# A change to a kernel

A Trainium2 kernel in raw Bass. Each change is traced through the code before it is run; then its result is given, and at the end why.

## The inputs

From the reference program:

~~~python
D_MODEL = 1024
BATCH = 1
SEQ = 256
DEPTH = 2
DEC_BATCH = 8
DEC_SEQ = 4
PAST_LEN = 2048
PAGE_SIZE = 128
N_A_LAYERS = DEPTH // 2
N_B_LAYERS = DEPTH - N_A_LAYERS
N_DENSE = (DEPTH + 1) // 2
N_MOE = DEPTH // 2
CONV_WIDTH = 31
N_HEADS = 16
HEAD_DIM = 64
N_KV_HEADS = 4
GROUP = N_HEADS // N_KV_HEADS
BLOCK = 64
TOP_N = 16
WINDOW = 512
CMP_HIDDEN = 2 * HEAD_DIM
FORCE_SCORE = 1e4
Q_BLOCK = 32
N_BUCKETS = 32
MAX_EXACT = N_BUCKETS // 2
MAX_DISTANCE = 128
D_FF = 2816
N_EXPERTS = 8
TOP_K_EXPERTS = 2
D_FF_EXPERT = 2816
KV_SLOTS = 6
PAGED_SLOTS = 4
EPS = 1e-6
NEG = -1e30
TINY = 1e-30
kernel_name = "yoco_conformer_conv_nsa_decoder_step"
~~~

The reference program's inputs, by name, type and shape:

~~~text
x_prompt: float32 [1, 256, 1024]
x_sample: float32 [8, 4, 1024]
cache_kv: float32 [160, 128, 4, 4, 64]
state_win_kv: float32 [8, 512, 2, 4, 64]
state_conv: float32 [1, 8, 30, 1024]
page_table: int32 [8, 16]
norm_mix: float32 [2, 1024]
norm_ffn: float32 [2, 1024]
norm_kv: float32 [1024]
norm_final: float32 [1024]
conv_w_pw1: float32 [1, 1024, 2048]
conv_b_pw1: float32 [1, 2048]
conv_w_dw: float32 [1, 31, 1024]
conv_b_dw: float32 [1, 1024]
conv_ln_g: float32 [1, 1024]
conv_ln_b: float32 [1, 1024]
conv_w_pw2: float32 [1, 1024, 1024]
conv_b_pw2: float32 [1, 1024]
w_kv: float32 [1024, 1536]
cmp_pos: float32 [2, 64, 64]
cmp_w1: float32 [2, 4096, 128]
cmp_w2: float32 [2, 128, 64]
nsa_w_in: float32 [1, 1024, 1072]
nsa_w_out: float32 [1, 1024, 1024]
rel_bias: float32 [32, 16]
ffn_w_gate: float32 [1, 1024, 2816]
ffn_w_up: float32 [1, 1024, 2816]
ffn_w_down: float32 [1, 2816, 1024]
moe_w_router: float32 [1, 1024, 8]
moe_w_gate: float32 [1, 8, 1024, 2816]
moe_w_up: float32 [1, 8, 1024, 2816]
moe_w_down: float32 [1, 8, 2816, 1024]
~~~

## The kernel

This version passes the check below. Parts that the changes do not touch are left out, as marked.

~~~python
import math
from contextlib import ExitStack
import numpy as np
import concourse.bass as bass
from concourse import mybir
F32 = mybir.dt.float32
I32 = mybir.dt.int32
ALU = mybir.AluOpType
ACT = mybir.ActivationFunctionType
AXX = mybir.AxisListType.X
P = 128
D = 1024
KD = D // P
# ... lines 14 to 17 left out
PAST, PAGE, NPG, NPHYS = 2048, 128, 16, 160
CW = 31
NH, HD, NKV, G = 16, 64, 4, 4
KVC = NKV * HD
# ... lines 22 to 25 left out
NBK = 32
DFF, FC = 2816, 22
NE = 8
GC = 3 * NH
EPS, NEG, TINY, FORCE = 1e-6, -1e30, 1e-30, 1e4
PAIRS = NB // 2
# ... lines 32 to 37 stand in the diff
    nf = np.maximum(n, 1).astype(np.float32)
    large = 16 + (np.log(nf / 16) / math.log(128 / 16) * 16).astype(np.int32)
    return np.where(n < 16, n, np.minimum(large, NBK - 1))
def constants():
    c = {}
    c["ident"] = np.eye(P)
# ... lines 44 to 93 left out
def build(nc, a, out):
    ctx = ExitStack()
    with ctx:
        sem_names = {}
        def sem(name):
            if name not in sem_names:
                sem_names[name] = ctx.enter_context(nc.semaphore(name))
            return sem_names[name]
        base0 = ctx.enter_context(nc.sbuf_tensor("arena", [P, ARENA // 4], F32))
        cursor = [0]
# ... lines 104 to 112 left out
        def take(*shape, parts=P):
            off = cursor[0]
            cursor[0] += int(np.prod(shape))
            return view(off, *shape, parts=parts)
        ring = take(RING, SLOT)
# ... lines 118 to 122 left out
        ident = take(P)
# ... lines 124 to 163 left out
        cursor[0] = R1 + HD * P
# ... lines 165 to 168 left out
        cursor[0] = R1 + 2 * 32 * P
# ... lines 170 to 178 left out
        cursor[0] = CC
# ... lines 180 to 198 left out
        before = take(P)
        flip = take(P)
        earl8 = take(64)
        erow = take(NE)
        assert cursor[0] * 4 <= ARENA
        C1 = CC - 2900
        cursor[0] = C1
# ... lines 206 to 238 left out
        cursor[0] = VHI
# ... lines 240 to 248 left out
        sp = take(2, 4)
# ... lines 250 to 272 left out
        XeT = take(KD, P)
        He = take(FC, P)
        Ye = take(D)
        ee = take(2, 2, P)
# ... lines 277 to 280 left out
        lg = take(3, NE)
        pe8 = take(3, NE)
        rk8 = take(3, NE)
        m8 = take(3, 8)
        mk8 = take(3, NE)
        comb = take(3, NE)
        pfx = take(3, NE)
        far = take(2, 3, NE)
        pick = take(3, 2, NE)
        rid = take(3, 2)
        wgt = take(3, 2)
# ... lines 292 to 302 stand in the diff
        assert top_l0 + D <= C1
        sizes = dict(l0=top_l0, cmp=top_cmp, pa=top_pa, moe=top_moe)
        assert max(sizes.values()) * 4 <= ARENA, (sizes, ARENA // 4)
        ps = ctx.enter_context(nc.psum_tensor("ps", [P, 8, 512], F32))
        xg_dram = nc.dram_tensor("xg_scratch", [(3 * NE + 2) * P, D], F32, kind="Internal").ap()
        yg_dram = nc.dram_tensor("yg_scratch", [3 * NE * P, D], F32, kind="Internal").ap()
# ... lines 309 to 344 left out
        NPRE = len(plan)
        full = [sem(f"ring_full{s}") for s in range(RING)]
        counts, need = [0] * RING, []
# ... lines 348 to 351 left out
        per = [len(range(s, 33, RING)) for s in range(RING)]
        M0 = -(-NPRE // RING) * RING
        START = dict(pw1=0, ffn=8, down=30, kv=41, win=47, wout=51)
        assert START["wout"] + 4 == NPRE
        slot_used = sem("slot_used")
# ... lines 357 to 374 left out
        def shifted(src):
            row, rest = list(src.ap[0]), [list(x) for x in src.ap[1:]]
# ... lines 377 to 381 left out
        def kv_unit(eng, page, pr, u):
# ... lines 383 to 396 left out
            if kt < 4:
                for n, pg in enumerate(pages):
                    row = base0[:, k0 + n * KVC:k0 + (n + 1) * KVC]
# ... lines 400 to 408 left out
        def _(sp):
            def weights(g0, g1):
                for g in range(g0, g1):
                    if g >= RING:
                        sp.wait_ge(slot_used, g - RING + 1)
                    s = g % RING
                    for dst, src in plan[g](ring[:, s, :]):
                        sp.dma_start(dst, src).then_inc(full[s], 16)
            def page(at):
                return sp.value_load(pagesI[0:1, bass.ds(at, 1) if not isinstance(at, int) else slice(at, at + 1)],
                                     min_val=0, max_val=NPHYS - 1)
            sp.dma_start(pagesI, a["page_table"].rearrange("b n -> (b n)").unsqueeze(0)).then_inc(sem("pt_in"), 16)
            for t, (t0, n) in enumerate(TILES):
                src = a["x_prompt"][0, t0:t0 + n] if t < 2 else a["x_sample"].rearrange("b t d -> (b t) d")
                sp.dma_start(xnat[0:n, t, :], src).then_inc(sem("in_x"), 16)
            for j in range(2):
                sp.dma_start(scn[:, j, :], a["state_conv"][0, 4 * j:4 * j + 4].rearrange("b r d -> (b r) d"))\
                   .then_inc(sem("in_x"), 16)
            weights(0, 8)
            sp.wait_ge(sem("pt_in"), 16)
            pages = [page(NPG + n) for n in range(NPG)]
            sp.wait_ge(slot_used, 8)
            for n in range(NPG):
                cmp_page(sp, "cmp_inB", pageB, n, pages[n])
            with sp.Fori(1, NB // 2, 1) as j:
                for h, (name, dst) in enumerate([("cmp_inA", pageA), ("cmp_inB", pageB)]):
                    pages = [page(j * (2 * NPG) + (h * NPG + n)) for n in range(NPG)]
                    sp.wait_ge(sem("cmp_used"), j * 2 + (h - 1))
                    for n, pg in enumerate(pages):
                        cmp_page(sp, name, dst, n, pg)
            sp.wait_ge(sem("cmp_used"), NB - 1)
            for j in range(4):
                sp.dma_start(pw2w[:, j], a["conv_w_pw2"][0][:, j * 256:(j + 1) * 256].rearrange("(k p) n -> p k n", p=P))\
                  .then_inc(sem("pw2_in"), 16)
# ... lines 443 to 449 stand in the diff
            for j in range(2):
                sp.wait_ge(sem("s_unit"), 5 * (PAIRS - 1) + 4 + j)
                weights(START["wout"] + j, START["wout"] + j + 1)
# ... lines 453 to 459 stand in the diff
                    if k < 22:
                        w = a["moe_w_up" if k % 2 else "moe_w_gate"][0]
                        c0 = (k // 2) * 256
                        src = w[bass.ds(e, 1), :, c0:c0 + 256].rearrange("e (k p) n -> p (e k) n", p=P)
                        dst = slot.rearrange("p (k n) -> p k n", k=KD)
                    else:
                        r0 = (k - 22) * 2 * P
                        src = a["moe_w_down"][0][bass.ds(e, 1), r0:r0 + 2 * P, :].rearrange(
# ... lines 468 to 473 stand in the diff
            over = sp.value_load(flag[0:1, 0:1], min_val=0, max_val=1)
            with sp.If(over):
                with sp.Fori(1, 3, 1) as r:
                    with sp.Fori(0, NE, 1) as e:
                        experts(e, r * NE + e)
            for t, (t0, n) in enumerate(TILES):
                sp.wait_ge(sem("y_ready"), t + 1)
                dst = out["y_prompt"][0, t0:t0 + n] if t < 2 else out["y_sample"].rearrange("b t d -> (b t) d")
                sp.dma_start(dst, hN[0:n, t, :]).then_inc(sem("y_stored"), 16)
            sp.wait_ge(sem("y_stored"), 48)
        @block.gpsimd
        def _(gp):
            def page(at):
                return gp.value_load(pagesI[0:1, bass.ds(at, 1) if not isinstance(at, int) else slice(at, at + 1)],
                                     min_val=0, max_val=NPHYS - 1)
            gp.wait_ge(sem("pt_in"), 16)
            gp.wait_ge(sem("x_mm"), KD)
            pages = [page(n) for n in range(NPG)]
            for n, pg in enumerate(pages):
                cmp_page(gp, "cmp_in0", pageA, n, pg)
            gp.wait_ge(sem("pw1_ev"), 4)
            accS = acc[:, :, TP:T].rearrange("p c (b t) -> p c b t", b=NB)
            prod = tprod.rearrange("p c (b t) -> p c b t", b=NB)
            def per_channel(c0):
                return vec[:, c0:c0 + KD].unsqueeze(2).unsqueeze(3).to_broadcast([P, KD, NB, TS])
            nc.gpsimd.tensor_tensor(accS, fullS[:, :, :, 0:TS], per_channel(TAP), ALU.mult).then_inc(sem("tail_acc"), 1)
            gp.wait_ge(sem("tail_acc"), 1)
            nc.gpsimd.tensor_tensor(accS, accS, per_channel(BDW), ALU.add).then_inc(sem("tail_acc"), 1)
            for w in range(1, CW):
                gp.wait_ge(sem("tail_acc"), w + 1)
                nc.gpsimd.tensor_tensor(prod, fullS[:, :, :, w:w + TS], per_channel(TAP + 8 * w), ALU.mult)\
                  .then_inc(sem("tail_prod"), 1)
                gp.wait_ge(sem("tail_prod"), w)
                nc.gpsimd.tensor_tensor(accS, accS, prod, ALU.add).then_inc(sem("tail_acc"), 1)
            gp.wait_ge(sem("cmp_used"), NB)
            nc.gpsimd.tensor_copy(tail.rearrange("p c (b r) -> p c b r", b=NB), fullS[:, :, :, TS:])\
              .then_inc(sem("tail_ready"), 1)
            gp.wait_ge(sem("convout_ready"), 3)
            gp.dma_start(out["conv_prompt"][0, 0], convo[0:30, 0, :]).then_inc(sem("stored"), 16)
            for j in range(2):
                gp.dma_start(out["conv_sample"][0, 4 * j:4 * j + 4].rearrange("b r d -> (b r) d"),
                             convo[0:120, 1 + j, :]).then_inc(sem("stored"), 16)
            gp.wait_ge(sem("stored"), 48)
            nc.gpsimd.memset(zero, 0.0).then_inc(sem("zero_made"), 1)
            gp.wait_ge(sem("zero_made"), 1)
# ... lines 519 to 525 stand in the diff
            gp.wait_ge(sem("wout_done"), 1)
            gain = a["norm_final"]
            gp.dma_start(gam, bass.AP(tensor=gain.tensor, offset=gain.offset, ap=[[0, P], [1, D]])).then_inc(sem("gam_in"), 16)
            gp.wait_ge(sem("xg_zero"), 26 * 16)
            gp.wait_ge(sem("rid_ready"), 1)
            for t, (t0, n) in enumerate(TILES):
                gp.wait_ge(sem("xr_ev"), t + 1)
                for j in range(2):
                    gp.indirect_dma_start(out=xg_dram[:, :],
                                          out_offset=bass.IndirectOffsetOnAxis(ap=ridI[0:n, 2 * t + j:2 * t + j + 1], axis=0),
                                          in_=Xn[0:n, t, :], in_offset=None).then_inc(sem("xg_out"), 16)
            gp.wait_ge(sem("y_all"), 1)
            for t, (t0, n) in enumerate(TILES):
                for j in range(2):
                    gp.indirect_dma_start(out=Gs[0:n, t, j, :], out_offset=None, in_=yg_dram[:, :],
                                          in_offset=bass.IndirectOffsetOnAxis(ap=ridI[0:n, 2 * t + j:2 * t + j + 1], axis=0))\
                      .then_inc(sem(f"g_in{t}"), 16)
        @block.scalar
        def _(act):
            sc = nc.scalar
            link = Link(act, "act_chain")
            act.dma_start(ident, a["ident"]).then_inc(sem("in_ident"), 16)
# ... lines 548 to 550 left out
            for v, r0, n in rows:
                src = v.rearrange("(n p) -> n p", p=P) if len(v.shape) == 1 else v.rearrange("a (n p) -> (a n) p", p=P)
                act.dma_start(vrow[r0:r0 + n, 0, :], src).then_inc(sem("in_vec"), 16)
# ... lines 554 to 577 left out
            for u in range(4):
                act.wait_ge(slot_used, START["pw1"] + 2 * u + 2)
# ... lines 580 to 586 left out
            def hidden_out(b):
                act.wait_ge(sem("cmp_used"), b + 1)
                bk = 2 * (b % 2)
                sc.activation(hid, ps[:, bk:bk + 2, 0:P], ACT.Copy).then_inc(sem("hid_ev"), 1)
# ... lines 591 to 597 left out
            def blocks_out(b):
                act.wait_ge(sem("co_mm"), b + 1)
                sc.activation(kcT[:, :, b, :], ps[:, 5, 0:2 * NBLK].rearrange("p (a b) -> p a b", a=2), ACT.Copy)
                sc.activation(vc[:, b, :], ps[0:NBLK, 5, 256:256 + KVC], ACT.Copy).then_inc(sem("co_ev"), 1)
# ... lines 602 to 609 left out
            sc.activation(pbias, ps[:, 5, 254:256], ACT.Copy).then_inc(sem("pb_ready"), 1)
# ... lines 611 to 613 left out
            for b in range(1, NB - 1):
                hidden_out(b)
                if b == NB - 2:
                    act.wait_ge(sem("ln_sum"), 1)
                    sc.activation(rstd, ps[:, 6, 0:T], ACT.Copy, scale=1.0 / D).then_inc(sem("ln_mean"), 1)
# ... lines 619 to 649 left out
            def tails_out(j):
                act.wait_ge(sem("convo_mm"), j + 1)
                n, bk = (30 if j == 0 else 120), (2, 6, 2)[j]
                sc.activation(convo[0:n, j, :], ps[0:n, bk:bk + 2, :].rearrange("p a b -> p (a b)"), ACT.Copy)\
# ... lines 654 to 658 left out
            for u in range(11):
                act.wait_ge(slot_used, START["ffn"] + 2 * u + 2)
                if u >= 2:
                    act.wait_ge(sem("ffn_ev"), u - 1)
                bk = 4 * (u % 2)
                sc.activation(e0[:, u % 2], ps[:, bk:bk + 2, 0:T], ACT.Silu).then_inc(sem("ffn_exp"), 1)
# ... lines 665 to 670 stand in the diff
            act.wait_ge(sem("toe_ev"), 1)
            act.dma_start(toe_dram, toe).then_inc(sem("toe_out"), 16)
            act.wait_ge(sem("toe_out"), 16)
            skew = bass.AP(tensor=toe_dram.tensor, offset=0, ap=[[1, P], [TOE, NH], [1, 2 * P]])
            act.wait_ge(sem("stored"), 48)
            act.dma_start(Tflip, skew).then_inc(sem("toe_in"), 16)
            for j in range(6):
                act.wait_ge(slot_used, START["kv"] + j + 1)
                bk = 4 * (j % 2)
                sc.activation(kv[:, 0:2, j * KVC:(j + 1) * KVC], ps[:, bk:bk + 2, 0:KVC], ACT.Copy)
                for r in range(4):
                    c0 = j * KVC + r * HD
                    ins = sc.activation(kv[0:TSN, 2, c0:c0 + HD], ps[32 * r:32 * r + 32, bk + 2, 0:HD], ACT.Copy)
# ... lines 684 to 694 left out
            for s in range(2):
                act.wait_ge(sem("kt_mm"), s + 1)
                sc.activation(KT[:, s], ps[:, 4 + 2 * s:6 + 2 * s, 0:T], ACT.Copy).then_inc(sem("kt_ev"), 1)
# ... lines 698 to 702 left out
            for j in range(4):
                act.wait_ge(slot_used, START["win"] + j + 1)
# ... lines 705 to 718 left out
            sc.activation(part, ps[:, 0, 0:P], ACT.Copy).then_inc(sem("pch_ready"), 1)
            act.wait_ge(sem("pcmp_used"), 2)
            sc.activation(chid, ps[:, 1, 0:16], ACT.Silu, bias=pbias[:, 0:1])
            sc.activation(chidV, ps[:, 1, 16:32].rearrange("p (k n) -> p k n", k=NKV).unsqueeze(2).to_broadcast([P, NKV, NH, 4]),
                          ACT.Silu, bias=pbias[:, 1:2]).then_inc(sem("pch_ready"), 1)
# ... lines 724 to 734 left out
            def pa_turned(i):
                w, nk = i % 2, P * (i % 2 + 1)
                act.wait_ge(sem("pa_tr"), i + 2)
                sc.activation(PTp[:, w].rearrange("p (q i) c -> p q (i c)", q=2)[:, :, 0:2 * nk],
                              ps[:, 4:6, 0:2 * nk], ACT.Copy).then_inc(sem("pa_pt"), 1)
# ... lines 740 to 746 left out
            sc.activation(PTc, ps[0:64, 6, 0:2 * P].rearrange("p (a b) -> p a b", a=2), ACT.Copy).then_inc(sem("pa_pt"), 1)
# ... lines 748 to 791 left out
            for t, (t0, n) in enumerate(TILES):
                act.wait_ge(sem("hn_mm"), t + 1)
                bk = 2 * (t % 2)
                sc.activation(hN[0:n, t, :], ps[0:n, bk:bk + 2, :].rearrange("p a b -> p (a b)"), ACT.Copy)\
                  .then_inc(sem("hn_ev"), 1)
            def rows_in(n):
                act.wait_ge(sem("xt_mm"), n)
                sc.activation(XeT, ps[:, 0:2, :].rearrange("p a (b c) -> p (a b) c", c=P), ACT.Copy).then_inc(sem("xe_ev"), 1)
            def next_rows(n):
                act.dma_start(XeN, xg_dram[bass.ds(n * P, P), :] if not isinstance(n, int) else xg_dram[n * P:(n + 1) * P, :])\
                   .then_inc(sem("xe_in"), 16)
            act.wait_ge(sem("xg_out"), 6 * 16)
            next_rows(0)
            rows_in(1)
            next_rows(1)
            def experts(turn):
                for u in range(11):
                    v = turn * 11 + u
                    act.wait_ge(slot_used, turn * EPAD + (M0 + 2 * u + 2))
                    act.wait_ge(sem("gu_ev"), v + 1)
                    sc.activation(ee[:, u % 2], ps[:, 2 + u % 2, 0:2 * P], ACT.Silu).then_inc(sem("gu_exp"), 1)
# ... lines 813 to 832 stand in the diff
                sc.activation(Gs[0:n, t, 0, :], hN[0:n, t, :], ACT.Square, accum_out=ssq[0:n, t:t + 1])\
                  .then_inc(sem("fin_sq"), 1)
                act.wait_ge(sem("fin_sq"), t + 1)
                sc.activation(ssq[0:n, t:t + 1], ssq[0:n, t:t + 1], ACT.Sqrt, scale=1.0 / D, bias=eps[0:n, :])\
                  .then_inc(sem("fin_root"), 1)
# ... lines 838 to 840 left out
        def _(dve):
# ... lines 842 to 848 left out
            for c in range(KD):
                dve.wait_ge(sem("x_mm"), c + 1)
                link(v.tensor_copy(hT[:, c, :], ps[:, 1 + c % 4, 0:T]))
                v.tensor_tensor(acc[:, c, :], hT[:, c, :], hT[:, c, :], ALU.mult)\
# ... lines 853 to 857 left out
            def norm_tail(n):
                dve.wait_ge(sem("norm_root"), n + 1)
                link(v.reciprocal(rstd, rstd))
                for c in range(KD):
                    col = NORM[n] + c
                    v.scalar_tensor_tensor(out=xnT[:, c, :], in0=hT[:, c, :], scalar=vec[:, col:col + 1],
                                           in1=rstd, op0=ALU.mult, op1=ALU.mult).then_inc(sem("norm_out"), 1)
            def norm(n, sq):
                for c in (slice(0, KD // 2), slice(KD // 2, KD)):
                    v.tensor_tensor(sq[:, c, :], hT[:, c, :], hT[:, c, :], ALU.mult).then_inc(sem("norm_sq"), 1)
# ... lines 868 to 910 left out
            for c in halves:
                link(v.tensor_tensor(acc[:, c, :], acc[:, c, :], every, ALU.subtract))
                v.tensor_tensor(sqc[:, c, :], acc[:, c, :], acc[:, c, :], ALU.mult).then_inc(sem("ln_centred"), 1)
            dve.wait_ge(sem("ln_root"), 1)
            link(v.reciprocal(rstd, rstd))
            for c in halves:
                v.tensor_tensor(acc[:, c, :], acc[:, c, :], every, ALU.mult).then_inc(sem("ln_hat"), 1)
# ... lines 918 to 926 left out
            for u in range(11):
                dve.wait_ge(sem("ffn_exp"), u + 1)
                e, bk = e0[:, u % 2], 4 * (u % 2)
                v.tensor_tensor(Hf[:, 2 * u:2 * u + 2, :], e, ps[:, bk + 2:bk + 4, 0:T], ALU.mult)\
                 .then_inc(sem("ffn_ev"), 1)
            dve.wait_ge(slot_used, START["down"] + 11)
            link(v.tensor_tensor(hT, hT, ps[:, :, 0:T], ALU.add))
            dve.wait_ge(sem("in_att"), 25 * 16)
            v.memset(rel33[NBK:NBK + 1, :], NEG)
            v.tensor_tensor(RB.rearrange("p (b h t) -> p b h t", b=2, h=NH),
                            rel4.unsqueeze(1).unsqueeze(3).to_broadcast([P, 2, NH, 4]),
                            ownt.unsqueeze(1).unsqueeze(1).to_broadcast([P, 2, NH, 4]), ALU.mult)\
             .then_inc(sem("rb_ready"), 1)
            norm(2, acc)
            dve.wait_ge(sem("stored"), 48)
            for c in range(KD):
                ins = v.scalar_tensor_tensor(out=xnQ[:, c, :], in0=hT[:, c, :], scalar=vec[:, MIX1 + c:MIX1 + c + 1],
                                             in1=rstd, op0=ALU.mult, op1=ALU.mult)
            ins.then_inc(sem("xq_ready"), 1)
            for kvi in range(2):
# ... lines 947 to 953 stand in the diff
            link(v.tensor_scalar(mneg, maskc, -1.0, -NEG, ALU.add, ALU.mult))
            link(v.tensor_tensor(biasc, ps[:, 4, 0:8 * NH].rearrange("p (a b c) -> p a b c", a=2, b=4),
                                 mneg.unsqueeze(3).to_broadcast([P, 2, 4, NH]), ALU.add))
            v.memset(Qbd, 0.0).then_inc(sem("prep1"), 1)
            dve.wait_ge(sem("prep1"), 1)
            dve.wait_ge(sem("q_ev"), 4)
            qv = QT[:, :, TP:T].rearrange("p (a g) (b t) -> p a g b t", a=2, b=NB)
            for q in range(2):
                for pr in range(2):
                    s = slice(64 * q, 64 * q + 64)
# ... lines 964 to 966 left out
            for pr in range(PAIRS):
                dve.wait_ge(sem("gs_mm"), PAIRS)
                tmp = small[:, 16:64].rearrange("p (h b) -> p h b", h=NH)
                link(v.tensor_tensor(tmp, ps[:, 6, pr * GC:(pr + 1) * GC].rearrange("p (h b) -> p h b", h=NH),
                                     rowh.unsqueeze(2).to_broadcast([P, NH, 3]), ALU.mult))
                link(v.tensor_reduce(gateS[:, pr, :], tmp.rearrange("p h b -> p b h"), AXX, ALU.add))
# ... lines 973 to 981 left out
            def blocks_in():
# ... lines 983 to 986 left out
                v.tensor_tensor(Pc, Pc, mc.unsqueeze(3).to_broadcast([P, 2, NH, 4]), ALU.subtract)                 .then_inc(sem("pa_max"), 1)
            def blocks_out():
# ... lines 989 to 994 left out
                v.tensor_tensor(Pc, Pc, cs.unsqueeze(3).to_broadcast([P, 2, NH, 4]), ALU.mult).then_inc(sem("pa_p"), 1)
# ... lines 996 to 1000 left out
            def back(i):
# ... lines 1002 to 1006 left out
                gate = gateP[:, qt, :].rearrange("p (a q g n) -> p a q g n", a=2, q=2, n=3)[:, pr, :, g, 1:3]
                each = sp[:, w, :].rearrange("p (q b) -> p q b", q=2)
                link(v.tensor_tensor(each, each, gate, ALU.mult))
                v.tensor_tensor(Sp[:, w, :, :, 0:nk], Sp[:, w, :, :, 0:nk],
                                each.unsqueeze(3).to_broadcast([P, 2, 2, nk]), ALU.mult).then_inc(sem("pa_p"), 1)
# ... lines 1012 to 1030 left out
            def blocks(pr):
# ... lines 1032 to 1034 left out
                v.tensor_reduce(sm[:, 0:1], x, AXX, ALU.max, negate=True).then_inc(sem("sc_max"), 1)
# ... lines 1036 to 1038 left out
                v.tensor_scalar(Pcs, x, sm[:, 1:2], None, ALU.mult).then_inc(sem("pc_ready"), 1)
                dve.wait_ge(sem("pc_ready"), 2 * pr + 1)
                v.tensor_scalar(x, Pcs, gateS[:, pr, 0:1], None, ALU.mult).then_inc(sem("pc_ready"), 1)
# ... lines 1042 to 1053 left out
            for pr in range(PAIRS):
                sel = selb[:, pr % 2, :]
                for kt in range(4):
                    dve.wait_ge(sem("s_unit"), 5 * pr + kt + 1)
                    bk = 4 + kt % 2
                    v.scalar_tensor_tensor(out=Sx[:, kt * 512:(kt + 1) * 512].rearrange("p (b l) -> p b l", b=8),
                                           in0=ps[:, bk, :].rearrange("p (b l) -> p b l", b=8), scalar=b31,
                                           in1=sel[:, 8 * kt:8 * kt + 8].unsqueeze(2).to_broadcast([P, 8, BLOCK]),
                                           op0=ALU.add, op1=ALU.add).then_inc(sem("s_ev"), 1)
# ... lines 1063 to 1066 left out
                v.tensor_tensor(Sx[:, NS:NS + 4], Sx[:, NS:NS + 4], maskw, ALU.add).then_inc(sem("s_ev"), 1)
# ... lines 1068 to 1077 left out
                v.tensor_reduce(sm[:, 4:5], smx[:, 5:7], AXX, ALU.max, negate=True).then_inc(sem("s_max"), 1)
# ... lines 1079 to 1104 left out
            for j in range(4):
                dve.wait_ge(slot_used, START["wout"] + j + 1)
                ins = v.tensor_tensor(hT[:, 2 * j:2 * j + 2, :], hT[:, 2 * j:2 * j + 2, :], ps[:, 2 * j:2 * j + 2, 0:T],
                                      ALU.add)
            ins.then_inc(sem("wout_done"), 1)
            dve.wait_ge(sem("wout_done"), 1)
            norm(3, sqM)
# ... lines 1112 to 1116 left out
            v.tensor_reduce(m8[:, :, 0:1], lg, AXX, ALU.max, negate=True).then_inc(sem("rt_max"), 1)
            si, sj = lg.unsqueeze(3).to_broadcast([P, 3, NE, NE]), lg.unsqueeze(2).to_broadcast([P, 3, NE, NE])
            link(v.tensor_tensor(rkB, sj, si, ALU.is_equal))
            for t in range(3):
                ins = v.tensor_tensor(rkB[:, t], rkB[:, t], earl8.rearrange("p (a b) -> p a b", a=NE), ALU.mult)
            v.tensor_tensor(rkA, sj, si, ALU.is_gt)
            link(v.memset(small[:, 6:7], 0.0))
            link(v.tensor_tensor(rkA, rkA, rkB, ALU.add))
            link(v.tensor_reduce(rk8, rkA, AXX, ALU.add))
            v.tensor_scalar(mk8, rk8, 2.0, None, ALU.is_lt).then_inc(sem("mk_ready"), 1)
            dve.wait_ge(sem("mk_ready"), 1)
            link(v.memset(pfx, 0.0))
# ... lines 1129 to 1139 stand in the diff
            link(ins)
            gath = rkA.rearrange("p t a b -> p t (a b)")[:, :, 0:2 * NE].rearrange("p t (j e) -> p t j e", j=2)
# ... lines 1142 to 1147 stand in the diff
            link(v.reciprocal(m8[:, :, 1:2], m8[:, :, 1:2]))
# ... lines 1149 to 1157 stand in the diff
                    dve.wait_ge(sem("gu_exp"), g + 1)
                    x, bk = ee[:, u % 2], 2 + u % 2
                    if u == 0:
                        dve.wait_ge(slot_used, turn * EPAD + M0)
# ... lines 1162 to 1169 stand in the diff
                with dve.Fori(1, 3, 1) as r:
                    with dve.Fori(0, NE, 1) as e:
                        turn = r * NE + e
                        experts(e, turn)
            fin = Link(dve, "final_chain")
            dve.wait_ge(sem("gam_in"), 16)
            for t, (t0, n) in enumerate(TILES):
                dve.wait_ge(sem(f"g_in{t}"), 32)
                for j in range(2):
                    ins = v.scalar_tensor_tensor(out=hN[0:n, t, :], in0=Gs[0:n, t, j, :], scalar=wgt[0:n, t, j:j + 1],
                                                 in1=hN[0:n, t, :], op0=ALU.mult, op1=ALU.add)
# ... lines 1181 to 1183 left out
            for t, (t0, n) in enumerate(TILES):
                dve.wait_ge(sem("fin_root"), t + 1)
                fin(v.reciprocal(ssq[0:n, t:t + 1], ssq[0:n, t:t + 1]))
                v.scalar_tensor_tensor(out=hN[0:n, t, :], in0=hN[0:n, t, :], scalar=ssq[0:n, t:t + 1], in1=gam[0:n, :],
                                       op0=ALU.mult, op1=ALU.mult).then_inc(sem("y_ready"), 1)
        @block.tensor
        def _(pe):
            mm, tr = nc.tensor.matmul, nc.tensor.transpose
# ... lines 1192 to 1206 left out
            tr(ps[:, 7, 256:380], vrow[0:124, 2, :], ident[0:124, 0:124]).then_inc(sem("vec_mm"), 1)
# ... lines 1208 to 1226 left out
            def slot(g):
                s, n = need[g]
                pe.wait_ge(full[s], n)
                return ring[:, s, :]
            def cols_view(s):
                return s.rearrange("p (k n) -> p k n", k=KD)
# ... lines 1233 to 1237 left out
            def gated(name, g0, units, first, second):
                for u in range(units):
# ... lines 1240 to 1242 left out
                    for j, off in enumerate((first, second)):
# ... lines 1244 to 1246 left out
                        ins.then_inc(slot_used, 1)
# ... lines 1248 to 1347 left out
            for k in range(11):
# ... lines 1349 to 1353 left out
                ins.then_inc(slot_used, 1)
            norm_sums(2, acc)
            pe.wait_ge(sem("in_att"), 25 * 16)
            pe.wait_ge(sem("rb_ready"), 1)
# ... lines 1358 to 1362 left out
            for j in range(6):
# ... lines 1364 to 1378 left out
                ins.then_inc(slot_used, 1)
# ... lines 1380 to 1387 left out
            for j in range(4):
                if j == 2:
                    pe.wait_ge(sem("kt_ev"), 2)
                w = cols_view(slot(START["win"] + j))
# ... lines 1392 to 1394 left out
                ins.then_inc(slot_used, 1)
# ... lines 1396 to 1406 left out
            x = cpbuf.rearrange("p s b (k d) -> p (s b k) d", k=NKV)
            for i in range(16):
                for kvi in range(2):
                    for half in range(2):
                        d, r = 2 * i + half, 2 * kvi + half
# ... lines 1412 to 1418 stand in the diff
            ins.then_inc(sem("pcmp_used"), 1)
            pe.wait_ge(sem("pch_ready"), 2)
            for k in range(NKV):
                pr, q = divmod(k, 2)
                mm(ps[64 * q:64 * q + 64, 4, pr * 4:(pr + 1) * 4], w2[:, 0, :], chid[:, k * 4:(k + 1) * 4],
# ... lines 1424 to 1430 left out
            for at in range(2 * G):
                for t in range(2):
                    ins = mm(blocks[:, t, at // G, :, at % G, :], QT[:, at, t * P:(t + 1) * P], kcTp[:, at // G],
                             start=True, stop=True, skip_group_check=True)
            ins.then_inc(sem("pa_qk"), 1)
            pe.wait_ge(sem("toe_in"), 16)
            def qk(i):
                g, (pr, qt) = i // 4, divmod(i % 4, 2)
# ... lines 1439 to 1462 left out
            def pv(i):
# ... lines 1464 to 1468 left out
                mm(ps[:, bk, 0:P], Vz[:, pr, g].rearrange("p q d -> p (q d)"), PTc[:, qt, :], start=True, stop=False,
                   skip_group_check=True)
# ... lines 1471 to 1497 left out
            def block_scores(pr):
                if pr:
                    pe.wait_ge(sem("ot_ev"), pr - 1)
                for b2, a2, r in quarters:
                    mm(ps[r, 6, 0:NBLK], query(pr, b2, a2), kcT[:, a2, 2 * pr + b2, :], start=True, stop=False,
                       skip_group_check=True)
# ... lines 1504 to 1534 left out
            def outputs_turned(pr):
                pe.wait_ge(sem("o_ready"), pr + 1)
                tr(ps[:, 6, P:2 * P], Od.rearrange("p a d -> p (a d)"), ident).then_inc(sem("ot_mm"), 1)
# ... lines 1538 to 1543 left out
            for pr in range(PAIRS):
# ... lines 1545 to 1551 left out
                for j in range(2):
# ... lines 1553 to 1555 left out
                    ins = mm(ps[:, 7, 32 * j:32 * j + 32], RB, ohs[:, WIN:WIN + TSN], start=False, stop=True,
                             skip_group_check=True)
# ... lines 1558 to 1579 left out
                for i in range(16):
                    for b2, a2, r in quarters:
                        mm(ps[r, 7, 0:P], PTa[:, i, r], Vp[:, b2, i, a2 * P:(a2 + 1) * P], start=(i == 0), stop=False,
                           skip_group_check=True)
# ... lines 1584 to 1593 left out
                for b2, a2, r in quarters:
                    ins = mm(ps[r, 7, 2 * P:3 * P], PTn[:, 2, r], vc[:, 2 * pr + b2, a2 * P:(a2 + 1) * P], start=True, stop=True,
                             skip_group_check=True)
# ... lines 1597 to 1599 left out
            for j in range(4):
# ... lines 1601 to 1603 left out
                ins.then_inc(slot_used, 1 if j < 3 else 1 + M0 - NPRE)
# ... lines 1605 to 1632 left out
            for t, (t0, n) in enumerate(TILES):
                if t == 2:
                    pe.wait_ge(sem("hn_ev"), 1)
                for c in range(KD):
                    ins = tr(ps[0:n, 2 * (t % 2) + c // 4, (c % 4) * P:(c % 4 + 1) * P], hT[:, c, t0:t0 + n], ident)
                ins.then_inc(sem("hn_mm"), 1)
            def rows_in(n):
                pe.wait_ge(sem("xe_in"), n * 16)
# ... lines 1641 to 1657 stand in the diff
                                ins = mm(dst, w[:, k, c * P:(c + 1) * P], XeT[:, k, :], start=(k == 0), stop=(k == KD - 1))
                        ins.then_inc(slot_used, 1)
                rows_in(turn + 2)
# ... lines 1661 to 1667 stand in the diff
                                     start=(k == 0 and kk == 0), stop=(k == 10 and kk == 1))
                    ins.then_inc(slot_used, 1 if k < 10 else 1 + EPAD - 33)
            pe.wait_ge(sem("hn_ev"), 3)
# ... lines 1671 to 1678 stand in the diff
                with pe.Fori(1, 3, 1) as r:
                    with pe.Fori(0, NE, 1) as e:
                        experts(r * NE + e)
ARENA = 207 * 1024
_OUTS = [("y_prompt", (1, TP, D)), ("y_sample", (NB, TS, D)), ("kv_prompt", (1, TP, 4, NKV, HD)),
# ... lines 1684 to 1700 left out
~~~

## The check

Each version is built for the chip and then run in the instruction-level simulator with its race detector on. The run must end, and the outputs must be finite and agree with the reference within bounds. A version can fail by a data race, a semaphore race, a deadlock, NaN or inf, wrong values, a read of memory that it has not written, or a refusal by the build. The simulator fills memory that was never written with NaN and refuses most reads of bytes that still belong to an earlier tile.

## Change 1, to the kernel above

~~~diff
--- before.py
+++ after.py
@@ -32,6 +32,8 @@
 RING = 5
 SLOT = 2048
 EPAD = 35
+CAP = P - 32
+YZERO = 22 * 16
 TOE = 2 * P + P - 1
 def bucket(dist):
     n = np.maximum(dist, 0)
@@ -292,11 +294,22 @@
         ssq = take(3)
         rkA = take(3, NE, NE)
         rkB = take(3, NE, NE)
+        HT = He.rearrange("p a b -> p (a b)")[:, 0:11 * 2 * CAP].rearrange("p (u c) -> p u c", u=11)
+        key8 = take(NE)
+        rank8 = take(NE)
+        place = take(2, NE)
+        cap8 = take(NE)
+        room8 = take(NE)
+        sort8 = take(NE, NE)
+        order8 = take(NE)
+        orderI = base0[0:1, cursor[0]:cursor[0] + NE].bitcast(I32)
+        cursor[0] += NE
         flag = base0[:, cursor[0]:cursor[0] + 1].bitcast(I32)
         flagf = base0[:, cursor[0] + 1:cursor[0] + 2]
         ridI = base0[:, cursor[0] + 2:cursor[0] + 8].bitcast(I32)
         cursor[0] += 8
         sqM = take(KD, T)
+        Hs = sqM.rearrange("p a b -> p (a b)")[:, 0:4 * P].rearrange("p (a b c) -> p a b c", a=2, b=2)
         top_moe = cursor[0]
         assert top_moe <= CC
         zero = view(top_l0, D)
@@ -443,7 +456,7 @@
             sp.wait_ge(sem("cmp_used"), NB)
             weights(8, START["wout"])
             sp.wait_ge(sem("xg_zero"), 26 * 16)
-            sp.wait_ge(sem("y_put"), 16 * 16)
+            sp.wait_ge(sem("y_put"), YZERO)
             for pr in range(PAIRS):
                 for u in range(0, 10, 2):
                     kv_unit(sp, page, pr, u)
@@ -453,7 +466,8 @@
             sp.wait_ge(sem("pt_tr"), 6 * PAIRS)
             weights(START["wout"] + 2, NPRE)
             sp.wait_ge(sem("o_mm"), PAIRS)
-            def experts(e, turn):
+            def experts(j, turn):
+                e = sp.value_load(orderI[0:1, bass.ds(j, 1)], min_val=0, max_val=NE - 1)
                 for k in range(33):
                     sp.wait_ge(slot_used, turn * EPAD + (M0 + k - RING + 1))
                     slot = ring[:, k % RING, :]
@@ -468,6 +482,7 @@
                             "e (k p) n -> p (e k) n", p=P)
                         dst = slot.rearrange("p (k n) -> p k n", k=2)
                     sp.dma_start(dst, src).then_inc(full[k % RING], 16)
+            sp.wait_ge(sem("rid_ready"), 2)
             with sp.Fori(0, NE, 1) as e:
                 experts(e, e)
             sp.wait_ge(sem("flag_ready"), 1)
@@ -519,7 +534,7 @@
             for b in range(3 * NE + 2):
                 gp.dma_start(xg_dram[b * P:(b + 1) * P, :], zero).then_inc(sem("xg_zero"), 16)
             gp.wait_ge(sem("xg_zero"), 26 * 16)
-            gp.wait_ge(sem("y_put"), 16 * 16)
+            gp.wait_ge(sem("y_put"), YZERO)
             for pr in range(PAIRS):
                 for u in range(1, 10, 2):
                     kv_unit(gp, page, pr, u)
@@ -665,6 +680,8 @@
             act.wait_ge(sem("zero_made"), 1)
             for b in range(NE, 3 * NE):
                 act.dma_start(yg_dram[b * P:(b + 1) * P, :], zero).then_inc(sem("y_put"), 16)
+            for b in (1, 2, 3, 5, 6, 7):
+                act.dma_start(yg_dram[b * P + CAP:(b + 1) * P, :], zero[0:P - CAP]).then_inc(sem("y_put"), 16)
             norm(2)
             act.wait_ge(sem("toe_mm"), 1)
             sc.activation(toe, ps[0:NH, 3, 0:TOE], ACT.Copy).then_inc(sem("toe_ev"), 1)
@@ -813,20 +830,47 @@
                 rows_in(turn + 2)
                 next_rows(turn + 2)
                 act.wait_ge(slot_used, turn * EPAD + (M0 + 33))
-                act.wait_ge(sem("y_put"), turn * 16 + 16 * 16)
+                act.wait_ge(sem("y_put"), turn * 48 + YZERO)
                 sc.activation(Ye, ps[:, 4:6, :].rearrange("p a b -> p (a b)"), ACT.Copy).then_inc(sem("y_ev"), 1)
                 act.wait_ge(sem("y_ev"), turn + 2)
-                act.dma_start(yg_dram[bass.ds(turn * P, P), :], Ye).then_inc(sem("y_put"), 16)
-            with act.Fori(0, NE, 1) as e:
-                experts(e)
+                for r0, n in ((0, 48), (48, 48), (96, 32)):
+                    act.dma_start(yg_dram[bass.ds(turn * P + r0, n), :], Ye[r0:r0 + n, :]).then_inc(sem("y_put"), 16)
+            def fewer(n, turn):
+                def columns_in(u):
+                    act.wait_ge(sem("ht_mm"), n * 11 + (u + 1))
+                    sc.activation(HT[:, u, :], ps[:, 7, 0:2 * CAP], ACT.Copy).then_inc(sem("ht_ev"), 1)
+                for u in range(11):
+                    if u:
+                        columns_in(u - 1)
+                    act.wait_ge(slot_used, turn * EPAD + (M0 + 2 * u + 2))
+                    act.wait_ge(sem("gu_ev"), turn * 11 + (u + 1))
+                    sc.activation(ee[:, u % 2, 0, :], ps[:, 2 + u % 2, 0:P], ACT.Silu)
+                    sc.activation(ee[64:, u % 2, 1, :], ps[0:64, 2 + u % 2, 2 * P:3 * P], ACT.Silu).then_inc(sem("gu_exp"), 1)
+                rows_in(turn + 2)
+                next_rows(turn + 2)
+                columns_in(10)
+                act.wait_ge(slot_used, turn * EPAD + (M0 + 33))
+                act.wait_ge(sem("y_put"), turn * 48 + YZERO)
+                y = Ye[:, 0:3 * 256].rearrange("p (g c) -> p g c", g=3)
+                sc.activation(y, ps[:, 4:7, 0:256], ACT.Copy).then_inc(sem("y_ev"), 1)
+                act.wait_ge(sem("y_ev"), turn + 2)
+                for g in range(3):
+                    act.dma_start(yg_dram[bass.ds(turn * P + 32 * g, 32), :].rearrange("t (j c) -> j t c", j=4), y[:, g, :])\
+                       .then_inc(sem("y_put"), 16)
+            with act.Fori(0, 2, 1) as h:
+                experts(h * 4)
+                with act.Fori(0, 3, 1) as s:
+                    fewer(h * 3 + s, h * 4 + (s + 1))
             act.wait_ge(sem("flag_ready"), 1)
             over = act.value_load(flag[0:1, 0:1], min_val=0, max_val=1)
             with act.If(over):
                 with act.Fori(1, 3, 1) as r:
                     with act.Fori(0, NE, 1) as e:
                         experts(r * NE + e)
-                act.wait_ge(sem("y_put"), 16 * 16 + 3 * NE * 16)
-            act.wait_ge(sem("y_put"), 16 * 16 + NE * 16)
+                act.wait_ge(sem("y_put"), YZERO + 3 * NE * 48)
+                act.wait_ge(sem("xe_in"), (3 * NE + 2) * 16)
+            act.wait_ge(sem("y_put"), YZERO + NE * 48)
+            act.wait_ge(sem("xe_in"), (NE + 2) * 16)
             act.sem_inc(sem("y_all"), 1)
             for t, (t0, n) in enumerate(TILES):
                 act.wait_ge(sem("summed"), t + 1)
@@ -947,7 +991,7 @@
                 c0 = 80 * kvi
                 first, second = (ident[:, c:c + 16].rearrange("p (b k) -> p k b", k=NKV) for c in (c0, c0 + 32))
                 ins = v.tensor_tensor(fold[:, kvi, :].rearrange("p (k b) -> p k b", k=NKV), first, second, ALU.add)
-            ins.then_inc(sem("fold_made"), 1)
+            ins.then_inc(sem("rb_ready"), 1)
             dve.wait_ge(sem("bias_mm"), 1)
             v.tensor_copy(b31, ps[:, 5, 0:1])
             mneg = small[:, 8:16].rearrange("p (a b) -> p a b", a=2)
@@ -1129,11 +1173,26 @@
             dve.wait_ge(sem("pfx_mm"), 1)
             v.tensor_copy(pfx[:, 0:2, :], ps[:, 5, 0:16].rearrange("p (t e) -> p t e", t=2))
             link(v.tensor_copy(pfx[0:TSN, 2, :], ps[0:TSN, 5, 16:24]))
-            for r in range(2):
-                ins = v.tensor_scalar(far[:, r], pfx, float(P * (r + 1)), float((NE - 1) * P), ALU.is_ge, ALU.mult)
-            link(ins)
-            v.tensor_tensor(pfx, pfx, erow.unsqueeze(1).to_broadcast([P, 3, NE]), ALU.add)
+            count = ps[:, 5, 24:32]
+            link(v.scalar_tensor_tensor(out=key8, in0=count, scalar=float(NE * P), in1=erow, op0=ALU.mult, op1=ALU.subtract))
+            link(v.tensor_tensor(sort8, key8.unsqueeze(1).to_broadcast([P, NE, NE]),
+                                 key8.unsqueeze(2).to_broadcast([P, NE, NE]), ALU.is_gt))
+            link(v.tensor_reduce(rank8, sort8, AXX, ALU.add))
+            v.tensor_scalar(cap8, rank8, 2.0, float(P - CAP), ALU.is_lt, ALU.mult)
+            v.tensor_scalar(place[:, 1], rank8, 1.0, 3.0, ALU.is_equal, ALU.mult)
+            link(v.scalar_tensor_tensor(out=place[:, 0], in0=rank8, scalar=2.0, in1=rank8, op0=ALU.is_ge, op1=ALU.subtract))
+            link(v.scalar_tensor_tensor(out=key8, in0=rank8, scalar=5.0, in1=place[:, 0], op0=ALU.is_ge, op1=ALU.subtract))
+            v.tensor_scalar(cap8, cap8, float(CAP), None, ALU.add)
+            link(v.tensor_tensor(place[:, 0], key8, place[:, 1], ALU.add))
+            v.tensor_scalar(room8, cap8, -1.0, float(NE * P), ALU.mult, ALU.add)
+            link(v.tensor_tensor(pfx, pfx, cap8.unsqueeze(1).to_broadcast([P, 3, NE]), ALU.subtract))
+            link(v.tensor_scalar(place[:, 1], place[:, 0], float(P), None, ALU.mult))
+            link(v.tensor_scalar(far[:, 1], pfx, float(P), float((NE - 1) * P), ALU.is_ge, ALU.mult))
+            link(v.scalar_tensor_tensor(out=far[:, 0], in0=pfx, scalar=0.0, in1=room8.unsqueeze(1).to_broadcast([P, 3, NE]),
+                                        op0=ALU.is_ge, op1=ALU.mult))
+            link(v.tensor_tensor(place[:, 0], place[:, 1], cap8, ALU.add))
             link(v.tensor_tensor(far[:, 0], far[:, 0], far[:, 1], ALU.add))
+            link(v.tensor_tensor(pfx, pfx, place[:, 0].unsqueeze(1).to_broadcast([P, 3, NE]), ALU.add))
             link(v.tensor_tensor(pfx, pfx, far[:, 0], ALU.add))
             for j in range(2):
                 ins = v.tensor_scalar(pick[:, :, j, :], rk8, float(j), None, ALU.is_equal)
@@ -1142,6 +1201,12 @@
             link(v.tensor_tensor(gath, pick, pfx.unsqueeze(2).to_broadcast([P, 3, 2, NE]), ALU.mult))
             link(v.tensor_reduce(rid, gath, AXX, ALU.add))
             v.tensor_copy(ridI, rid.rearrange("p t j -> p (t j)")).then_inc(sem("rid_ready"), 1)
+            row = place[0:1, 1]
+            link(v.tensor_tensor(sort8[0:1], row.unsqueeze(1).to_broadcast([1, NE, NE]),
+                                 erow[0:1].unsqueeze(2).to_broadcast([1, NE, NE]), ALU.is_equal))
+            link(v.tensor_tensor(sort8[0:1], sort8[0:1], erow[0:1].unsqueeze(1).to_broadcast([1, NE, NE]), ALU.mult))
+            link(v.tensor_reduce(order8[0:1], sort8[0:1], AXX, ALU.add))
+            v.tensor_scalar(orderI, order8[0:1], 1.0 / P, None, ALU.mult).then_inc(sem("rid_ready"), 1)
             dve.wait_ge(sem("rt_exp"), 1)
             link(v.tensor_tensor(pe8, pe8, mk8, ALU.mult))
             link(v.tensor_reduce(m8[:, :, 1:2], pe8, AXX, ALU.add))
@@ -1149,9 +1214,9 @@
             link(v.tensor_tensor(comb, pe8, m8[:, :, 1:2].to_broadcast([P, 3, NE]), ALU.mult))
             link(v.tensor_tensor(pick, pick, comb.unsqueeze(2).to_broadcast([P, 3, 2, NE]), ALU.mult))
             link(v.tensor_reduce(wgt, pick, AXX, ALU.add))
-            v.tensor_reduce(flagf, ps[:, 5, 24:32], AXX, ALU.max).then_inc(sem("cnt_ready"), 1)
-            dve.wait_ge(sem("cnt_ready"), 1)
-            v.tensor_scalar(flag, flagf, float(P), None, ALU.is_gt).then_inc(sem("flag_ready"), 1)
+            link(v.tensor_tensor(key8, ps[:, 5, 24:32], cap8, ALU.subtract))
+            link(v.tensor_reduce(flagf, key8, AXX, ALU.max))
+            v.tensor_scalar(flag, flagf, 0.0, None, ALU.is_gt).then_inc(sem("flag_ready"), 1)
             def experts(e, turn):
                 for u in range(11):
                     g = turn * 11 + u
@@ -1162,8 +1227,19 @@
                     v.tensor_tensor(He[:, 2 * u:2 * u + 2, :], x,
                                     ps[:, bk, 2 * P:].rearrange("p (a b) -> p a b", a=2), ALU.mult)\
                      .then_inc(sem("gu_ev"), 1)
-            with dve.Fori(0, NE, 1) as e:
-                experts(e, e)
+            def fewer(n, turn):
+                for u in range(11):
+                    x, w, bk = ee[:, u % 2], u % 2, 2 + u % 2
+                    dve.wait_ge(sem("gu_exp"), turn * 11 + (u + 1))
+                    if u >= 2:
+                        dve.wait_ge(sem("ht_mm"), n * 11 + (u - 1))
+                    v.tensor_tensor(Hs[:, w, 0, :], x[:, 0, :], ps[:, bk, P:2 * P], ALU.mult)
+                    v.tensor_tensor(Hs[64:, w, 1, :], x[64:, 1, :], ps[64:, bk, 2 * P:3 * P], ALU.mult)\
+                     .then_inc(sem("gu_ev"), 1)
+            with dve.Fori(0, 2, 1) as h:
+                experts(h, h * 4)
+                with dve.Fori(0, 3, 1) as s:
+                    fewer(h * 3 + s, h * 4 + (s + 1))
             dve.wait_ge(sem("flag_ready"), 1)
             over = dve.value_load(flag[0:1, 0:1], min_val=0, max_val=1)
             with dve.If(over):
@@ -1412,7 +1488,7 @@
                         ins = mm(ps[32 * r:32 * r + 32, 0, 0:P], x[:, :, d], w1[:, kvi, d, :], start=(i == 0),
                                  stop=(i == 15), skip_group_check=True)
             ins.then_inc(sem("pcmp_used"), 1)
-            pe.wait_ge(sem("fold_made"), 1)
+            pe.wait_ge(sem("rb_ready"), 2)
             pe.wait_ge(sem("pch_ready"), 1)
             for kvi in range(2):
                 ins = mm(ps[:, 1, 16 * kvi:16 * kvi + 16], part, fold[:, kvi, :], start=True, stop=True)
@@ -1641,17 +1717,17 @@
                 for c in range(KD):
                     ins = tr(ps[:, c // 4, (c % 4) * P:(c % 4 + 1) * P], XeN[:, c * P:(c + 1) * P], ident)
                 ins.then_inc(sem("xt_mm"), 1)
+            def eslot(turn, k):
+                s = k % RING
+                pe.wait_ge(full[s], turn * (16 * per[s]) + (counts[s] + 16 * (k // RING + 1)))
+                return ring[:, s, :]
             def experts(turn):
-                def eslot(k):
-                    s = k % RING
-                    pe.wait_ge(full[s], turn * (16 * per[s]) + (counts[s] + 16 * (k // RING + 1)))
-                    return ring[:, s, :]
                 pe.wait_ge(sem("xe_ev"), turn + 1)
                 for u in range(11):
                     pe.wait_ge(sem("gu_ev"), turn * 11 + (u + 1))
                     bk = 2 + u % 2
                     for j in range(2):
-                        w = cols_view(eslot(2 * u + j))
+                        w = cols_view(eslot(turn, 2 * u + j))
                         for c in range(2):
                             dst = ps[:, bk, (2 * j + c) * P:(2 * j + c + 1) * P]
                             for k in range(KD):
@@ -1661,7 +1737,7 @@
                 pe.wait_ge(sem("y_ev"), turn + 1)
                 pe.wait_ge(sem("gu_ev"), turn * 11 + 13)
                 for k in range(11):
-                    w = eslot(22 + k).rearrange("p (k n) -> p k n", k=2)
+                    w = eslot(turn, 22 + k).rearrange("p (k n) -> p k n", k=2)
                     for kk in range(2):
                         for c in range(2):
                             ins = mm(ps[:, 4 + c, :], He[:, 2 * k + kk, :], w[:, kk, 512 * c:512 * (c + 1)],
@@ -1671,8 +1747,59 @@
             rows_in(1)
             pe.sem_inc(sem("y_ev"), 1)
             pe.sem_inc(sem("gu_ev"), 2)
-            with pe.Fori(0, NE, 1) as e:
-                experts(e)
+            def fewer(n, turn):
+                def quarter(j):
+                    return slice(32 * j, 32 * j + 32)
+                def columns_out(u):
+                    pe.wait_ge(sem("gu_ev"), turn * 11 + (u + 3))
+                    if u:
+                        pe.wait_ge(sem("ht_ev"), n * 11 + u)
+                    tr(ps[:, 7, 0:P], Hs[:, u % 2, 0, :], ident)
+                    tr(ps[:, 7, P:2 * CAP], Hs[64:, u % 2, 1, :], ident[64:, 64:]).then_inc(sem("ht_mm"), 1)
+                pe.wait_ge(sem("xe_ev"), turn + 1)
+                for u in range(11):
+                    pe.wait_ge(sem("gu_ev"), turn * 11 + (u + 1))
+                    bk = 2 + u % 2
+                    gate = cols_view(eslot(turn, 2 * u))
+                    for k in range(KD):
+                        for j in range(4):
+                            g, h = divmod(j, 2)
+                            mm(ps[quarter(j), bk, 0:P], XeT[:, k, quarter(g)], gate[:, k, h * P:(h + 1) * P], start=(k == 0),
+                               stop=(k == KD - 1), skip_group_check=True)
+                    if u:
+                        columns_out(u - 1)
+                    up = cols_view(eslot(turn, 2 * u + 1))
+                    for k in range(KD):
+                        for j in range(4):
+                            m, h = divmod(j, 2)
+                            ins = mm(ps[quarter(j), bk, 2 * P:3 * P], XeT[:, k, quarter(2)], (gate, up)[m][:, k, h * P:(h + 1) * P],
+                                     start=(k == 0), stop=(k == KD - 1), skip_group_check=True)
+                    ins.then_inc(slot_used, 1)
+                    for k in range(KD):
+                        for j in range(4):
+                            g, h = divmod(j, 2)
+                            ins = mm(ps[quarter(j), bk, P:2 * P], XeT[:, k, quarter(g)], up[:, k, h * P:(h + 1) * P], start=(k == 0),
+                                     stop=(k == KD - 1), skip_group_check=True)
+                    ins.then_inc(slot_used, 1)
+                rows_in(turn + 2)
+                pe.wait_ge(sem("y_ev"), turn + 1)
+                for k in range(11):
+                    if k == 1:
+                        columns_out(10)
+                    if k in (0, 10):
+                        pe.wait_ge(sem("ht_ev"), n * 11 + (10 if k == 0 else 11))
+                    w = eslot(turn, 22 + k).rearrange("p (k n) -> p k n", k=2)
+                    for kk in range(2):
+                        for g in range(3):
+                            for j in range(4):
+                                ins = mm(ps[quarter(j), 4 + g, 0:256], HT[:, k, 64 * g + 32 * kk:64 * g + 32 * kk + 32],
+                                         w[:, kk, 256 * j:256 * (j + 1)], start=(k == 0 and kk == 0), stop=(k == 10 and kk == 1),
+                                         skip_group_check=True)
+                    ins.then_inc(slot_used, 1 if k < 10 else 1 + EPAD - 33)
+            with pe.Fori(0, 2, 1) as h:
+                experts(h * 4)
+                with pe.Fori(0, 3, 1) as s:
+                    fewer(h * 3 + s, h * 4 + (s + 1))
             pe.wait_ge(sem("flag_ready"), 1)
             over = pe.value_load(flag[0:1, 0:1], min_val=0, max_val=1)
             with pe.If(over):
~~~

### Trace

1. Hunks in order:
- `CAP = 96`, `YZERO = 352`.
- `HT` over `He`; eight small routing buffers; `Hs` over `sqM`.
- SP and Pool `y_put` waits.
- SP reads an expert id from `orderI` after `rid_ready` 2.
- Six more zero DMAs into `yg_dram`.
- ACT: `y_put` steps of 48, `fewer`, loops of 2 x (1 + 3), end waits on `xe_in`.
- `fold_made` becomes `rb_ready` 2.
- DVE ranking, new `pfx` arithmetic, `orderI`, new flag.
- DVE `fewer` with `Hs`.
- PE `eslot` takes `turn`; `fewer` uses banks 2, 3, 7 and 4 to 6, with `ht_mm` and `ht_ev`.

2. Space. The new buffers are 8+8+16+8+8+64+8+8 = 128 words, 512 bytes. `assert top_moe <= CC` guards them; its total cannot be formed from the printed lines. `HT` needs 11*192 = 2112 words of `He`'s 2816, and `Hs` 512 words of `sqM`. Both fit.

3. Ranking. `erow` holds 128e, so `key8 = 1024*count - 128e` is unique and exact in fp32. `sort8[i][j] = key8[j] > key8[i]`, hence rank 0 is the busiest. `place[:, 0] = (r>=2) - r`, then `key8 = (r>=5) + r - (r>=2)`, plus 3 where r is 1. Ranks 0..7 give 0, 4, 1, 2, 3, 5, 6, 7, a permutation. Caps are 128 for ranks 0 and 1 (turns 0 and 4), otherwise 96. That matches `experts(h * 4)` and three `fewer` turns.

4. Row ids, for position p. Below cap: (p-cap) + 128*place + cap = 128*place + p. At or above cap, `room8 = 1024 - cap` gives 128*(8+place) + p-cap. From p-cap = 128, 896 more gives block 16+place at offset p-cap-128. With 288 tokens p-cap stays below 192. Correct. The flag is max(count-cap) > 0, so any overflow runs the extra rounds.

5. Are the unlinked DVE writes visible? `cap8` and `place[:, 1]` are unlinked, but linked instructions follow before their readers. `cap8 += CAP` precedes `link(place[:, 0])`, after which `room8` reads it. `room8` is followed by three linked instructions before `far[:, 0]`. VectorE is a strict FIFO, so each later completion covers the earlier write. `Link` itself is left out; its use elsewhere is increment then wait.

6. `count = ps[:, 5, 24:32]` is now needed on every partition. Its producer is left out. The old reduction read all partitions too, though only partition 0 mattered; the rank must agree across partitions. A broadcast count fits the [P, 8] shape, but no printed line proves it. The last read at `key8 - cap8` precedes DVE's turn-0 `gu_ev`, on which PE waits before writing bank 5.

7. `orderI`: for turn i, the row selects the expert with 128*place == 128i and sums 128e; times 1/128 this is exactly e. SP loads it after `rid_ready` 2; Pool still needs only 1. Both increments are DVE's, in order. SP's new wait cannot block routing, since all wout weights were issued before it. The overflow loop passes j = e, so the block's expert matches.

8. `y_put`. Zero DMAs are 16 + 6 = 22, 352 = `YZERO`. Each turn puts 3*16 = 48. Turn 0 waits 352, turn 1 400, turn 7 688; the end is 736, or 1504 with overflow. `Ye` is rewritten only after all earlier stores landed. The new zero rows are 96..127 of blocks 1-3 and 5-7, which `fewer` never writes.

9. `xe_in`: `next_rows` 0, 1, then turn+2 for eight turns, ten in all, equal to `NE + 2`. Overflow makes 26, matching 26 scratch blocks.

10. `fewer`, gate and up. Quarter j holds tokens 32g..32g+31 and column half h; columns 2P:3P hold gate in quarters 0-1 and up in 2-3 for token group 2. Each matmul has K = 128, M = 32, N = 128, on column tile 32j. Could a `start` clear an open group? The three column ranges run one after another, and interleaved groups sit in different quadrants. The Trainium skill's PSUM page makes the zero region bank x written quadrants, so no group loses its bits.

11. ACT reads `ps[0:64]` into `ee[64:]`, and DVE multiplies by `ps[64:]`: start partitions 0 and 64, one PSUM input, fp32. Only written bytes are read. The halves of `Hs` slot 1 and `ee` slot 1 below partition 64 have no reader.

12. Transposes: `Hs[:, w, 0]` gives 128 columns. `Hs[64:, w, 1]` with `ident[64:, 64:]` gives [128, 64] at 128:192. `HT` column 64g+32kk then is token group g, half kk, as the down matmuls use it. The first transpose uses all rows, so the two are not independent row tiles; they share the array's upper rows.

13. Semaphores for n = 0, turn = 1. `gu_ev` is seeded with 2, so it is 13 at the start. PE u=0 waits 12, u=1 waits 13. `columns_out(0)` waits 14, unit 0 done. `columns_out(9)` waits 23 and `ht_ev` 9. ACT issues `columns_in(9)` at the head of u=10, so PE's `ht_ev` 10 at k=0 is met. `columns_out(10)` waits `gu_ev` 24; ACT `columns_in(10)` then raises `ht_ev` to 11, awaited at k=10. No cycle. For n = 5 the last counts are 66.

14. Does DVE overwrite `Hs` too soon? At u >= 2 it waits `ht_mm` n*11+u-1, covering unit u-2. At u = 0, 1 of the next turn, `gu_exp` follows `slot_used` from PE matmuls behind `columns_out(10)`, and the Trainium skill's tensor page says matmuls complete in order. Closed.

15. `He` against `HT`: DVE at turn 4, u=0 waits `slot_used` 140+M0, reached by PE's last down matmul of turn 3, which followed `ht_ev` 33. ACT's first `HT` write waits for a transpose behind turn 0's down reads. Both directions are ordered.

16. Ring. The first increment of a unit comes after the last gate read, the second after the last up read. Turn total is 22 + 10 + 3 = 35 = `EPAD`. ACT's M0+33 is met only by the final +3. Banks 4 to 6 then are fully written in columns 0:256 and quiet.

17. Store: DRAM AP [4, 32, 256] against SBUF `y[:, g, :]` [128, 256]. Counts are 32768 on both sides, and order (j, t, c) equals partition 32j+t. The SBUF side steps partitions only in dim 0. Whether the builder takes unlike ranks is in no printed line.

18. `rb_ready` 2 replaces `fold_made`: same engine, after the `fold` writes, and the earlier wait needs only 1. The removed `cnt_ready` wait is replaced by a link.

19. Weighing: index algebra, counts and buffer reuse all close. The riskiest new access is ACT's `HT` write over `He`; the `ht_mm` wait behind in-order PE reads closes it. Residual doubts are the store's unlike shapes and the unseen count producer. The forecast is a pass.

Verdict before the run: it passes the check (chance of passing: 77 in 100).

### Result

The version passed the check. It also gave the right result on a Trainium2 chip.

## Why change 1 passed

A near version failed with a semaphore race:

~~~text
SemaphoreRace: The program ends on core 0 but no engine of the core is ordered after these semaphore increments. Wait for each on core 0 before the program ends (a plain Pool drain also waits for Pool's own DMAs):
  semaphore $217 xe_in: Activation (I-5044) (incremented it to 160)
~~~

From that version to this one:

~~~diff
--- before.py
+++ after.py
@@ -34,4 +34,5 @@
 EPAD = 35
 CAP = P - 32
+YZERO = 22 * 16
 TOE = 2 * P + P - 1
 def bucket(dist):
@@ -456,5 +457,5 @@
             weights(8, START["wout"])
             sp.wait_ge(sem("xg_zero"), 26 * 16)
-            sp.wait_ge(sem("y_put"), 16 * 16)
+            sp.wait_ge(sem("y_put"), YZERO)
             for pr in range(PAIRS):
                 for u in range(0, 10, 2):
@@ -534,5 +535,5 @@
                 gp.dma_start(xg_dram[b * P:(b + 1) * P, :], zero).then_inc(sem("xg_zero"), 16)
             gp.wait_ge(sem("xg_zero"), 26 * 16)
-            gp.wait_ge(sem("y_put"), 16 * 16)
+            gp.wait_ge(sem("y_put"), YZERO)
             for pr in range(PAIRS):
                 for u in range(1, 10, 2):
@@ -680,4 +681,6 @@
             for b in range(NE, 3 * NE):
                 act.dma_start(yg_dram[b * P:(b + 1) * P, :], zero).then_inc(sem("y_put"), 16)
+            for b in (1, 2, 3, 5, 6, 7):
+                act.dma_start(yg_dram[b * P + CAP:(b + 1) * P, :], zero[0:P - CAP]).then_inc(sem("y_put"), 16)
             norm(2)
             act.wait_ge(sem("toe_mm"), 1)
@@ -828,5 +831,5 @@
                 next_rows(turn + 2)
                 act.wait_ge(slot_used, turn * EPAD + (M0 + 33))
-                act.wait_ge(sem("y_put"), turn * 48 + 16 * 16)
+                act.wait_ge(sem("y_put"), turn * 48 + YZERO)
                 sc.activation(Ye, ps[:, 4:6, :].rearrange("p a b -> p (a b)"), ACT.Copy).then_inc(sem("y_ev"), 1)
                 act.wait_ge(sem("y_ev"), turn + 2)
@@ -848,5 +851,5 @@
                 columns_in(10)
                 act.wait_ge(slot_used, turn * EPAD + (M0 + 33))
-                act.wait_ge(sem("y_put"), turn * 48 + 16 * 16)
+                act.wait_ge(sem("y_put"), turn * 48 + YZERO)
                 y = Ye[:, 0:3 * 256].rearrange("p (g c) -> p g c", g=3)
                 sc.activation(y, ps[:, 4:7, 0:256], ACT.Copy).then_inc(sem("y_ev"), 1)
@@ -865,6 +868,8 @@
                     with act.Fori(0, NE, 1) as e:
                         experts(r * NE + e)
-                act.wait_ge(sem("y_put"), 16 * 16 + 3 * NE * 48)
-            act.wait_ge(sem("y_put"), 16 * 16 + NE * 48)
+                act.wait_ge(sem("y_put"), YZERO + 3 * NE * 48)
+                act.wait_ge(sem("xe_in"), (3 * NE + 2) * 16)
+            act.wait_ge(sem("y_put"), YZERO + NE * 48)
+            act.wait_ge(sem("xe_in"), (NE + 2) * 16)
             act.sem_inc(sem("y_all"), 1)
             for t, (t0, n) in enumerate(TILES):
~~~

The fragile place is the end of ACT's expert loops. `next_rows(0)`, `next_rows(1)` and eight calls of `next_rows(turn + 2)` raise `xe_in` to 160, but PE's last `rows_in(turn + 2)` asks for only 9*16 = 144. The near version stopped there, and the message, which states the rule, names that increment to 160. In this version `act.wait_ge(sem("xe_in"), (NE + 2) * 16)` orders it before the end. The overflow branch waits for (3*8 + 2)*16 = 416.

The kernel before the change had no such wait either. Likely protection there: each turn's last DMA on ACT's queue was the 128-row `Ye` store, whose `y_put` was awaited. The Trainium skill's page on DMA bandwidth and descriptors says such a DMA uses 16 engines, and that each engine's semaphore increment lands after that engine's earlier writes. Turn 7 now ends in `fewer`, whose stores have a slowest DRAM dimension of 4 (`"t (j c) -> j t c", j=4`), so by that page they use at most 4 engines. They no longer cover the 16-engine `XeN` load. That the checker reasons this way is an inference.

The other differing lines zero `yg_dram` rows 96 to 127 of six blocks and raise the base from 256 to 352; the message does not concern them.

The trace in hindsight. The forecast was right. The closest step was 9, which counted ten loads against `NE + 2`. It did not say that the final load has no other waiter, nor that the new 4-way store likely removed the older cover. Step 19 instead named the `HT` write over `He` as riskiest, so the real risk was met by count only. Steps 3, 5 and 6 leaned on left-out lines: the contents of `erow`, the body of `Link`, and the producer of `count`. The result settles for the tested inputs the open doubts of steps 6 and 17: `count` served on the partitions used, and the builder took the store with unlike ranks. Whether the overflow branch ran is not shown.

To carry over. When the last DMAs on a queue are reshaped or split, check that every earlier DMA's final semaphore value still has a waiter before the program ends, and recount the engines used from the slowest dimension of both access patterns.
